# Final layer norm folded into the expert stage's block, working in place on an existing buffer

A Trainium2 kernel in raw Bass, reviewed for correctness before it was run.

## The reference

~~~python
import math
import jax, jax.numpy as jnp
from jax import lax
import numpy as np
D_MODEL = 1024
BATCH = 1
SEQ = 1024
DEPTH = 1
SSM_GROUP = 16
SSM_GROUPS = 32
SSM_WIDTH = SSM_GROUP * SSM_GROUPS
SSM_STATE = 64
HEAD_DIM = 64
HEADS_PER_GROUP = 8
ATTN_PATTERNS = ((128, 1), (512, 4), (2048, 16))
N_ATTN_GROUPS = 3
ATTN_WIDTH = HEADS_PER_GROUP * HEAD_DIM
QKV_WIDTH = N_ATTN_GROUPS * ATTN_WIDTH
QBLK = 128
IN_WIDTH = SSM_WIDTH + 3 * QKV_WIDTH + 2 * D_MODEL
SPLIT_POINTS = (SSM_WIDTH, SSM_WIDTH + QKV_WIDTH, SSM_WIDTH + 2 * QKV_WIDTH,
                SSM_WIDTH + 3 * QKV_WIDTH, SSM_WIDTH + 3 * QKV_WIDTH + D_MODEL)
N_EXPERTS = 64
TOP_K = 8
N_EXPERT_GROUPS = 8
TOPK_GROUPS = 4
EXPERT_HIDDEN = 256
SHARED_HIDDEN = 256
ROUTED_SCALE = 2.5
DISPATCH_BLK = 128
LN_EPS = 1e-5
DEEPNORM_ALPHA = (2 * DEPTH) ** 0.25
DEEPNORM_BETA = (8 * DEPTH) ** -0.25
kernel_name = "s5_dilated_attn_gated_moe_deepnorm"
def layer_norm(x, g, b):
    xf = x.astype(jnp.float32)
    mu = jnp.mean(xf, axis=-1, keepdims=True)
    var = jnp.mean(jnp.square(xf - mu), axis=-1, keepdims=True)
    y = (xf - mu) * lax.rsqrt(var + LN_EPS) * g.astype(jnp.float32) + b.astype(jnp.float32)
    return y.astype(x.dtype)
def swiglu(x, w_gate, w_up, w_down):
    return (jax.nn.silu(x @ w_gate) * (x @ w_up)) @ w_down
def s5_branch(u, lam_re, lam_im, log_dt, b_re, b_im, c_re, c_im, d_skip, w_glu):
    B, L, _ = u.shape
    f32 = jnp.float32
    lam = lax.complex(lam_re.astype(f32), lam_im.astype(f32))
    dt = jnp.exp(log_dt.astype(f32))[:, None]
    lam_bar = jnp.exp(lam * dt)
    b_bar = ((lam_bar - 1.0) / lam)[:, :, None] * lax.complex(b_re.astype(f32), b_im.astype(f32))
    c = lax.complex(c_re.astype(f32), c_im.astype(f32))
    ug = u.astype(f32).reshape(B, L, SSM_GROUPS, SSM_GROUP)
    bu = jnp.einsum('blgc,gpc->blgp', ug.astype(jnp.complex64), b_bar)
    a = jnp.broadcast_to(lam_bar, (1, L) + lam_bar.shape)
    def combine(e1, e2):
        a1, s1 = e1
        a2, s2 = e2
        return a1 * a2, a2 * s1 + s2
    _, states = lax.associative_scan(combine, (a, bu), axis=1)
    y = jnp.real(jnp.einsum('blgp,gcp->blgc', states, c)) + d_skip.astype(f32) * ug
    y = jax.nn.gelu(y.reshape(B, L, SSM_WIDTH))
    y = y * jax.nn.sigmoid(y @ w_glu.astype(f32))
    return y.astype(u.dtype)
def dilated_window_attention(q, k, v, window, dilation):
    B, L, H, Dh = q.shape
    steps = window // dilation
    n = L // dilation
    nb = -(-n // QBLK)
    pad = nb * QBLK - n
    def to_blocks(t):
        t = t.reshape(B, n, dilation, H, Dh).transpose(0, 2, 3, 1, 4)
        t = jnp.pad(t, ((0, 0), (0, 0), (0, 0), (0, pad), (0, 0)))
        return t.reshape(B, dilation, H, nb, QBLK, Dh)
    def with_prev(t):
        prev = jnp.pad(t, ((0, 0), (0, 0), (0, 0), (1, 0), (0, 0), (0, 0)))[:, :, :, :-1]
        return jnp.concatenate([prev, t], axis=4)
    qb = to_blocks(q)
    kc = with_prev(to_blocks(k))
    vc = with_prev(to_blocks(v))
    s = jnp.einsum('bdhnqc,bdhnkc->bdhnqk', qb, kc).astype(jnp.float32) * (HEAD_DIM ** -0.5)
    qi = jnp.arange(QBLK)[:, None]
    kj = jnp.arange(2 * QBLK)[None, :]
    dist = qi + QBLK - kj
    blk = jnp.arange(nb)[:, None, None]
    allowed = (dist >= 0) & (dist <= steps) & (blk * QBLK + kj - QBLK >= 0)
    s = jnp.where(allowed, s, -jnp.inf)
    m = jnp.max(s, axis=-1, keepdims=True)
    p = jnp.exp(s - m)
    denom = jnp.sum(p, axis=-1)
    o = jnp.einsum('bdhnqk,bdhnkc->bdhnqc', p, vc.astype(jnp.float32)) / denom[..., None]
    lse = m[..., 0] + jnp.log(denom)
    def from_blocks(t):
        t = t.reshape((B, dilation, H, nb * QBLK) + t.shape[5:])[:, :, :, :n]
        t = jnp.moveaxis(t, 3, 1)
        return t.reshape((B, L, H) + t.shape[4:])
    return from_blocks(o), from_blocks(lse)
def token_mixer(x, w_in, b_in, lam_re, lam_im, log_dt, b_re, b_im, c_re, c_im, d_skip,
                w_glu, w_br_ssm, w_br_attn, w_out):
    B, L, _ = x.shape
    proj = x @ w_in + b_in
    u, q, k, v, g_ssm, g_attn = jnp.split(proj, SPLIT_POINTS, axis=-1)
    y_ssm = s5_branch(u, lam_re, lam_im, log_dt, b_re, b_im, c_re, c_im, d_skip, w_glu) @ w_br_ssm
    q = q.reshape(B, L, N_ATTN_GROUPS, HEADS_PER_GROUP, HEAD_DIM)
    k = k.reshape(B, L, N_ATTN_GROUPS, HEADS_PER_GROUP, HEAD_DIM)
    v = v.reshape(B, L, N_ATTN_GROUPS, HEADS_PER_GROUP, HEAD_DIM)
    outs, lses = [], []
    for g, (window, dilation) in enumerate(ATTN_PATTERNS):
        o_g, lse_g = dilated_window_attention(q[:, :, g], k[:, :, g], v[:, :, g], window, dilation)
        outs.append(o_g)
        lses.append(lse_g)
    wts = jax.nn.softmax(jnp.stack(lses, axis=0), axis=0)
    y_attn = jnp.einsum('gblh,gblhc->blhc', wts, jnp.stack(outs, axis=0))
    y_attn = y_attn.reshape(B, L, ATTN_WIDTH).astype(x.dtype) @ w_br_attn
    merged = jax.nn.sigmoid(g_ssm) * y_ssm + jax.nn.sigmoid(g_attn) * y_attn
    return merged @ w_out
def moe_ffn(x, router_w, router_bias, w_gate, w_up, w_down, sh_gate, sh_up, sh_down):
    B, L, D = x.shape
    N = B * L
    x2 = x.reshape(N, D)
    scores = jax.nn.sigmoid((x2 @ router_w).astype(jnp.float32))
    sel = scores + router_bias.astype(jnp.float32)
    grp_score = lax.top_k(sel.reshape(N, N_EXPERT_GROUPS, N_EXPERTS // N_EXPERT_GROUPS), 2)[0].sum(-1)
    _, top_grp = lax.top_k(grp_score, TOPK_GROUPS)
    grp_mask = jax.nn.one_hot(top_grp, N_EXPERT_GROUPS).sum(axis=1) > 0
    expert_mask = jnp.repeat(grp_mask, N_EXPERTS // N_EXPERT_GROUPS, axis=1)
    _, idx = lax.top_k(jnp.where(expert_mask, sel, -jnp.inf), TOP_K)
    gates = jnp.take_along_axis(scores, idx, axis=1)
    gates = gates / jnp.sum(gates, axis=-1, keepdims=True) * ROUTED_SCALE
    nk = N * TOP_K
    flat_e = idx.reshape(nk)
    order = jnp.argsort(flat_e)
    sorted_e = flat_e[order]
    tok = (order // TOP_K).astype(jnp.int32)
    gate_sorted = gates.reshape(nk)[order]
    counts = jnp.bincount(flat_e, length=N_EXPERTS)
    start = jnp.cumsum(counts) - counts
    pad_counts = (counts + DISPATCH_BLK - 1) // DISPATCH_BLK * DISPATCH_BLK
    pad_end = jnp.cumsum(pad_counts)
    pad_start = pad_end - pad_counts
    dest = pad_start[sorted_e] + jnp.arange(nk, dtype=jnp.int32) - start[sorted_e]
    n_rows = nk + N_EXPERTS * DISPATCH_BLK
    n_blocks = n_rows // DISPATCH_BLK
    row_tok = jnp.zeros((n_rows,), jnp.int32).at[dest].set(tok)
    row_gate = jnp.zeros((n_rows,), jnp.float32).at[dest].set(gate_sorted)
    blk_e = jnp.minimum(jnp.searchsorted(pad_end, jnp.arange(n_blocks, dtype=jnp.int32) * DISPATCH_BLK,
                                         side='right'), N_EXPERTS - 1)
    def expert_block(acc, blk):
        e, rows, g = blk
        yb = swiglu(x2[rows], w_gate[e], w_up[e], w_down[e])
        return acc.at[rows].add(yb * g[:, None].astype(x2.dtype)), None
    routed, _ = lax.scan(expert_block, jnp.zeros_like(x2),
                         (blk_e, row_tok.reshape(n_blocks, DISPATCH_BLK),
                          row_gate.reshape(n_blocks, DISPATCH_BLK)))
    shared = swiglu(x2, sh_gate, sh_up, sh_down)
    return (routed + shared).reshape(B, L, D)
def setup_inputs(seed: int = 0) -> dict:
    key = jax.random.key(seed)
    ks = jax.random.split(key, 32)
    f32 = jnp.float32
    nrm = lambda k, shape, scale: jax.random.normal(k, shape, f32) * scale
    Dl = DEPTH
    lam_re = -0.5 + nrm(ks[3], (Dl, SSM_GROUPS, SSM_STATE), 0.01)
    lam_im = math.pi * jnp.arange(SSM_STATE, dtype=f32) + nrm(ks[4], (Dl, SSM_GROUPS, SSM_STATE), 0.01)
    log_dt = jax.random.uniform(ks[5], (Dl, SSM_GROUPS), f32, math.log(1e-3), math.log(1e-1))
    return {
        "x": nrm(ks[0], (BATCH, SEQ, D_MODEL), 1.0),
        "w_in": nrm(ks[1], (Dl, D_MODEL, IN_WIDTH), D_MODEL ** -0.5),
        "b_in": nrm(ks[2], (Dl, IN_WIDTH), 0.02),
        "ssm_lam_re": lam_re,
        "ssm_lam_im": lam_im,
        "ssm_log_dt": log_dt,
        "ssm_b_re": nrm(ks[6], (Dl, SSM_GROUPS, SSM_STATE, SSM_GROUP), (2 * SSM_GROUP) ** -0.5),
        "ssm_b_im": nrm(ks[7], (Dl, SSM_GROUPS, SSM_STATE, SSM_GROUP), (2 * SSM_GROUP) ** -0.5),
        "ssm_c_re": nrm(ks[8], (Dl, SSM_GROUPS, SSM_GROUP, SSM_STATE), (2 * SSM_STATE) ** -0.5),
        "ssm_c_im": nrm(ks[9], (Dl, SSM_GROUPS, SSM_GROUP, SSM_STATE), (2 * SSM_STATE) ** -0.5),
        "ssm_d": nrm(ks[10], (Dl, SSM_GROUPS, SSM_GROUP), 1.0),
        "w_glu": nrm(ks[11], (Dl, SSM_WIDTH, SSM_WIDTH), SSM_WIDTH ** -0.5),
        "w_br_ssm": nrm(ks[12], (Dl, SSM_WIDTH, D_MODEL), SSM_WIDTH ** -0.5 * DEEPNORM_BETA),
        "w_br_attn": nrm(ks[13], (Dl, ATTN_WIDTH, D_MODEL), ATTN_WIDTH ** -0.5 * DEEPNORM_BETA),
        "w_out": nrm(ks[14], (Dl, D_MODEL, D_MODEL), D_MODEL ** -0.5 * DEEPNORM_BETA),
        "ln1_g": 1.0 + nrm(ks[15], (Dl, D_MODEL), 0.02),
        "ln1_b": nrm(ks[16], (Dl, D_MODEL), 0.02),
        "router_w": nrm(ks[17], (Dl, D_MODEL, N_EXPERTS), D_MODEL ** -0.5),
        "router_bias": nrm(ks[18], (Dl, N_EXPERTS), 0.01),
        "exp_w_gate": nrm(ks[19], (Dl, N_EXPERTS, D_MODEL, EXPERT_HIDDEN), D_MODEL ** -0.5),
        "exp_w_up": nrm(ks[20], (Dl, N_EXPERTS, D_MODEL, EXPERT_HIDDEN), D_MODEL ** -0.5),
        "exp_w_down": nrm(ks[21], (Dl, N_EXPERTS, EXPERT_HIDDEN, D_MODEL), EXPERT_HIDDEN ** -0.5 * DEEPNORM_BETA),
        "sh_w_gate": nrm(ks[22], (Dl, D_MODEL, SHARED_HIDDEN), D_MODEL ** -0.5),
        "sh_w_up": nrm(ks[23], (Dl, D_MODEL, SHARED_HIDDEN), D_MODEL ** -0.5),
        "sh_w_down": nrm(ks[24], (Dl, SHARED_HIDDEN, D_MODEL), SHARED_HIDDEN ** -0.5 * DEEPNORM_BETA),
        "ln2_g": 1.0 + nrm(ks[25], (Dl, D_MODEL), 0.02),
        "ln2_b": nrm(ks[26], (Dl, D_MODEL), 0.02),
    }
def reference(x, w_in, b_in, ssm_lam_re, ssm_lam_im, ssm_log_dt, ssm_b_re, ssm_b_im, ssm_c_re, ssm_c_im,
              ssm_d, w_glu, w_br_ssm, w_br_attn, w_out, ln1_g, ln1_b, router_w, router_bias,
              exp_w_gate, exp_w_up, exp_w_down, sh_w_gate, sh_w_up, sh_w_down, ln2_g, ln2_b):
    for l in range(DEPTH):
        mix = token_mixer(x, w_in[l], b_in[l], ssm_lam_re[l], ssm_lam_im[l], ssm_log_dt[l],
                          ssm_b_re[l], ssm_b_im[l], ssm_c_re[l], ssm_c_im[l], ssm_d[l],
                          w_glu[l], w_br_ssm[l], w_br_attn[l], w_out[l])
        x = layer_norm(DEEPNORM_ALPHA * x + mix, ln1_g[l], ln1_b[l])
        ffn = moe_ffn(x, router_w[l], router_bias[l], exp_w_gate[l], exp_w_up[l], exp_w_down[l],
                      sh_w_gate[l], sh_w_up[l], sh_w_down[l])
        x = layer_norm(DEEPNORM_ALPHA * x + ffn, ln2_g[l], ln2_b[l])
    return x
_drawn_inputs = setup_inputs
def setup_inputs(seed=0):
    import zlib
    import numpy as np
    out = dict(_drawn_inputs(seed))
    spreads = {}
    factors = {'b_in': 3.845,
     'ssm_lam_re': 64.0,
     'ssm_lam_im': 25.8,
     'ssm_log_dt': 29.304,
     'ssm_b_re': 33.632,
     'ssm_b_im': 36.944,
     'ssm_c_re': 36.496,
     'ssm_c_im': 34.4,
     'ln2_g': 7.869,
     'ln2_b': 7.862}
    for name, (base, spread) in spreads.items():
        noise = np.random.default_rng([zlib.crc32(name.encode()), seed]).standard_normal(out[name].shape)
        drawn = base * np.exp(spread * noise) if base else spread * noise
        out[name] = __import__('jax').numpy.asarray(drawn.astype(out[name].dtype))
    for name, factor in factors.items():
        out[name] = (out[name] * factor).astype(out[name].dtype)
    return out
~~~

## The kernel before

This version passed the check below.

Parts that the change does not touch are left out, as marked.

~~~python
from contextlib import ExitStack
import numpy as np
import concourse.bass as bass
from concourse import mybir
F32 = mybir.dt.float32
F32R = mybir.dt.float32r
BF16 = mybir.dt.bfloat16
FP16 = mybir.dt.float16
I32 = mybir.dt.int32
ALU = mybir.AluOpType
ACT = mybir.ActivationFunctionType
AX = mybir.AxisListType
P = 128
D = 1024
L = 1024
KD = D // P
NT = L // P
SSM_W, SSM_C, SSM_G, SSM_N = 512, 16, 32, 64
PAIRS = SSM_G // 2
T = 8
NCH = L // T
KP0 = (T - 1) * SSM_C
NG, NH, DH = 3, 8, 64
HP = NH // 2
QKV = NG * NH * DH
IN_W = SSM_W + 3 * QKV + 2 * D
C_Q, C_K, C_V, C_GS, C_GA = SSM_W, SSM_W + QKV, SSM_W + 2 * QKV, SSM_W + 3 * QKV, SSM_W + 3 * QKV + D
NB_COL = IN_W // P
ROW = DH + 2
NE, EH = 64, 256
TOPK = 8
CAP = 160
REST = CAP - P
NEG = -1.0e30
ROUND = 1.5 * 2.0 ** 23
ALPHA = 2.0 ** 0.25
LN_EPS = 1e-5
LO = 2.0 ** -3
# ... lines 39 to 59 left out
class Memory:
    def __init__(self, nc, stack):
        self.nc, self.stack, self.sems = nc, stack, []
        stack.callback(self.clear)
# ... lines 64 to 67 left out
    def sb(self, name, shape, dt=F32):
        return self.stack.enter_context(self.nc.sbuf_tensor(name, shape, dt))
    def ps(self, name, shape, dt=F32):
        return self.stack.enter_context(self.nc.psum_tensor(name, shape, dt))
    def sem(self, name):
        self.sems.append(self.nc.alloc_semaphore(name))
# ... lines 74 to 189 left out
class FirstWeights:
    RAW, WR, TURNS = 3, 2, NG * HP
    def __init__(self, m, io):
        self.raw = m.sb("w_raw_first", [P, 2048])
        self.hi, self.lo = m.sb("w_hi_first", [P, 1024], F32R), m.sb("w_lo_first", [P, 1024], F32R)
# ... lines 195 to 204 left out
    def columns(self, n):
        which, h = n % 2, n // 2
        return self.w_d[:, :, (C_Q, C_K)[which] + P * h:(C_Q, C_K)[which] + P * h + P]
    def load(self, sp):
        sp.dma_start(self.qk_raw, self.columns(0)).then_inc(self.ld_qk, 16)
        sp.dma_start(self.k_first, self.columns(1)).then_inc(self.ld_k0, 16)
        for n in range(self.RAW):
            sp.dma_start(self.v_raw[:, n, :], self.w_d[:, n, C_V:C_V + 512]).then_inc(self.ld_v[n], 16)
    def split_hi(self, act):
        act.wait_ge(self.ld_qk, 16)
        act.activation(self.q_hi, self.qk_raw, ACT.Copy, scale=-LO).then_inc(self.hi_made, 1)
    def split_lo(self, dve):
        dve.wait_ge(self.hi_made, 1)
        dve.scalar_tensor_tensor(out=self.q_lo, in0=self.qk_raw, scalar=-LO, in1=self.q_hi.bitcast(F32),
                                 op0=ALU.mult, op1=ALU.subtract).then_inc(self.lo_made, 1)
def mixer_input(nc, m, cst, io, xT_hi, xT_lo, keep, scr, first):
    with ExitStack() as stack:
        a = Memory(nc, stack)
        x_tok = keep["x_tok"]
        RAW, WR = 4, 2
# ... lines 225 to 274 left out
        TURNS = SSM_G // 4
# ... lines 276 to 280 left out
        N_PAR = 4
# ... lines 282 to 314 left out
        with nc.Block() as block:
            @block.sync
            def _(sp):
# ... lines 318 to 341 left out
                sp.wait_ge(zero_ready, 1)
                sp.dma_start(scr["k_pad"][:, :, 0:KP0], zeros[0:SSM_C, 0:KP0].unsqueeze(1).broadcast_to((SSM_C, SSM_G, KP0))).then_inc(stored, 16)
                for g2 in range(2):
                    rows = slice(64 * g2, 64 * g2 + 64)
                    sp.dma_start(scr["c_op"][rows, :, P * (1 - g2):P * (1 - g2) + P], zeros[rows, :].unsqueeze(1).broadcast_to((64, 2 * PAIRS, P))
                                 ).then_inc(stored, 16)
                sp.wait_ge(cpow_ready, 1)
                for g2 in range(2):
                    rows = slice(64 * g2, 64 * g2 + 64)
                    sp.dma_start(scr["c_op"][rows, :, P * g2:P * g2 + P],
                                 c_pow[rows, :, :, 1:T + 1, :].rearrange("p r a t c -> p (r a) (t c)")).then_inc(stored, 16)
                sp.wait_ge(kd_ready, 1)
                sp.dma_start(scr["k_pad"][:, :, KP0:KP0 + P], k_resp[:, :, :]).then_inc(first.k_pad_stored, 16)
                sp.wait_ge(stored, 16 * 5)
            @block.gpsimd
            def _(pool):
# ... lines 358 to 370 left out
            def _(pe):
                pe.wait_ge(cst["ident_ready"], 1)
                for s in range(NT):
                    pe.wait_ge(ld_x[s], 16)
# ... lines 375 to 476 left out
            def _(dve):
# ... lines 478 to 494 left out
                for n in range(WR, 2 * KD):
# ... lines 496 to 500 left out
                    if n == KD - 4:
                        dve.wait_ge(den_ready, 1)
                        dve.reciprocal(rden[:, :], scratch[:, 11, :]).then_inc(rden_ready, 1)
                    if n == KD + 1:
                        for s in range(2, 4):
# ... lines 506 to 516 left out
                def stage(it, first=False):
                    if not first:
                        dve.wait_ge(turned, it)
                    J = (P, 2, T, SSM_C)
# ... lines 521 to 555 left out
class LateBuffers:
    def __init__(self, nc):
        with ExitStack() as stack:
            t = Memory(nc, stack)
# ... lines 560 to 587 left out
def attention(nc, m, cst, io, xT_hi, xT_lo, keep, scr, first, late, merged):
    with ExitStack() as stack:
        a = Memory(nc, stack)
        RAW, WR = 3, 2
        NBLK, NU, TURNS = 8, 16, NG * HP
        GU = NU * HP
# ... lines 594 to 630 left out
        HALVES = 2 * HP
        s5_op = first.v_raw[:, :, :].rearrange("p a b -> p (a b)").rearrange("p (j n) -> p j n", j=2)
        PAIR_AT = (7, 15, 19, 23, 27, 31, 33, 36, 38, 41, 44, 46, 49, 51, 53, 55)
        LATE = 16 * (HP - 1)
# ... lines 635 to 725 left out
        def sp_store(sp, g, hp, half):
# ... lines 727 to 733 left out
            else:
                dst = rows.rearrange("(p b) c -> p b c", b=8)[:, 4 * half:4 * half + 4, cols]
            sp.dma_start(dst, src).then_inc(stored[half], 16)
        def sp_turn(sp, h):
            for half in range(2):
# ... lines 739 to 746 left out
        def act_split(act, n):
# ... lines 748 to 752 left out
            if h:
                act.wait_ge(proj_done, 4 * (h - 1) + 2 * which + 2)
            act.activation(qk_hi[which], raw_of(n), ACT.Copy, scale=1.0 if which else -LO).then_inc(qk_hi_made, 1)
        def dve_split(dve, n):
            which = n % 2
# ... lines 758 to 781 left out
        def act_high(act, h, which, half):
# ... lines 783 to 790 left out
            for h2 in range(2):
                rows = rows_of(h2)
                act.activation(half_out(two[h2][rows, :], g, half), half_in(ps_p[rows, half, :], g), ACT.Identity,
                               bias=bias_of(which, h, rows)).then_inc(proj_hi, 1)
        def dve_low(dve, h, which, half):
            n, g, par = 4 * h + 2 * which + half, h // HP, h % 2
# ... lines 797 to 847 left out
        EARLY = 3
# ... lines 849 to 875 left out
        def dve_max(dve, w):
            h, blk, h2 = unit(w)
            g, n = h // HP, width(w)
            if w % NU % 8 == 0 and 0 < h <= 2 * HP:
                dve.wait_ge(stored[w % NU // 8], 16 * h)
            elif w % NU % 8 == 0 and h:
                dve.wait_ge(o_used, 2 * (h - 2 * HP - 1) + w % NU // 8 + 1)
# ... lines 883 to 887 left out
            dve.tensor_tensor_reduce(out=probs[:, w % 2, 0:n], in0=ps_st[:, w % 2, 0:n], in1=mask, scale=1.0, scalar=-4.0 * NEG,
                                     op0=ALU.add, op1=ALU.min, accum_out=o_stage[:, blk, at:at + 1]).then_inc(m_ready, 1)
        def dve_turned(dve, w):
            n = width(w)
# ... lines 892 to 931 left out
        def act_exp(act, w):
# ... lines 933 to 935 left out
            act.activation(probs[:, w % 2, 0:n], probs[:, w % 2, 0:n], ACT.Exp, scale=-1.0,
                           bias=o_stage[:, blk, at + 1:at + 2],
                           accum_out=o_stage[:, blk, at:at + 1]).then_inc(p_ready, 1)
        def act_turned(act, w):
            n = width(w)
# ... lines 941 to 974 left out
        def sp_load_prev(sp, n):
# ... lines 976 to 980 left out
            for g in range(NG - 1):
                for j in range(2):
                    sp.wait_ge(stored[j], 16 * (HP * g + hp + 1))
                sp.dma_start(late.prev[:, n % 2, :, g, :],
                             scr["att"][g].rearrange("(p s) c -> p s c", s=NT)[:, 4 * half:4 * half + 4, 2 * ROW * hp:2 * ROW * hp + 2 * ROW]
# ... lines 986 to 1035 left out
        def dve_shift(dve, ch, n):
# ... lines 1037 to 1043 left out
            ch(dve.tensor_tensor(shift[:, :, 0:2], before, low.unsqueeze(2).broadcast_to((P, 4, 2, 2)), ALU.subtract))
            dve.tensor_tensor(shift[:, :, 2], own, low, ALU.subtract).then_inc(shift_ready, 1)
        def act_shift(act, n):
            shift, raised, _, _, _, _ = weights(n)
            act.wait_ge(shift_ready, n + 1)
            if n:
                act.wait_ge(wts_ready, n)
            act.activation(raised.rearrange("p b g h -> p (b g h)"), shift.rearrange("p b g h -> p (b g h)"), ACT.Exp, scale=-1.0).then_inc(exp_ready, 1)
        def dve_weights(dve, ch, n):
            hp, half, units = half_of(n)
# ... lines 1054 to 1078 left out
        LAST_ORDER = (0, 1, 2, 3)
        NAMES = ("gs", "ga", "bs", "ba")
        KS, BANK = (KD, KD, 4, 4), (6, 4, 2, 0)
# ... lines 1082 to 1139 left out
        def dve_glu(dve, k):
            dve.wait_ge(glu_hi_made, k + 1)
            dve.tensor_tensor(late.glu_lo[:, k, :], late.glu_raw[k], late.glu_hi[:, k, :].bitcast(F32), ALU.subtract).then_inc(glu_lo_made, 1)
        def load(sp, w, j):
            sp.dma_start(raw[w], src[w](j)).then_inc(ld_m[w], 16)
        def sp_load_y(sp, i):
# ... lines 1146 to 1244 left out
        def act_gate(act, w, j, h):
            act.wait_ge(done[w], 2 * j + h + 1)
            act.activation(sig[:, w, half(h)], bank(BANK[w] + h), ACT.Sigmoid, bias=bias[:, w:w + 1]).then_inc(sig_made[w], 1)
        def act_turn(act, j, more):
            act.wait_ge(gate_bias_ready, j + 1)
# ... lines 1250 to 1352 left out
        with nc.Block() as block:
# ... lines 1354 to 1426 left out
            def _(pool):
# ... lines 1428 to 1449 left out
                gate_bias = keep["bias_T"][:, C_GS // P:C_GS // P + 2 * KD].rearrange("p (w j) -> p w j", w=2)
                pool.tensor_copy(late.bias[:, :], gate_bias[:, :, 0]).then_inc(gate_bias_ready, 1)
                with pool.Fori(1, KD) as j:
                    pool.wait_ge(sig_made[0], 2 * j)
                    pool.wait_ge(sig_made[1], 2 * j)
                    pool.tensor_copy(late.bias[:, :].unsqueeze(2), gate_bias[:, :, bass.ds(j, 1)]).then_inc(gate_bias_ready, 1)
def by_row(t):
    return t.rearrange("p (q k) -> p q k", k=KD)
def by_chunk(t):
    return t.rearrange("p (k q) -> p q k", k=KD)
class ItemRows:
    def __init__(self, m, merged, scr):
        flat = merged[:, :, :].rearrange("p a b -> p (a b)")
        self.pos_m = flat[:, 4096:4608].rearrange("p (s e) -> p s e", s=NT)
# ... lines 1464 to 1544 left out
def project_and_route(nc, m, cst, io, merged, it, scr):
    with ExitStack() as stack:
# ... lines 1547 to 1559 left out
        SHARES = (4, 5, 0, 1, 2, 3, 6, 7)
# ... lines 1561 to 1574 left out
        SUM, NEG_MEAN, SQUARES, ROOT, SCALE, EPS = range(6)
        cell = lambda s, j: agg[:, s, j:j + 1]
        W = (P, NT, NE)
# ... lines 1578 to 1592 left out
        NX = (L - 1) // CAP
# ... lines 1594 to 1627 left out
        with nc.Block() as block:
            @block.sync
            def _(sp):
                def load_x(s):
                    sp.dma_start(rows(s), x_d[:, s, :]).then_inc(ld_x[slot_of[s]], 16)
                for j in range(KD):
# ... lines 1634 to 1636 left out
                    if j == 1:
                        sp.dma_start(r_raw[:, :, :], by_k("router_w")).then_inc(ld_r, 16)
                        sp.dma_start(bias[:, :], io["router_bias"].broadcast_to((P, NE))).then_inc(ld_b, 16)
                        sp.dma_start(raw[0], by_k("sh_w_gate")).then_inc(ld_sh[0], 16)
                        for t, src in ((gain, io["ln1_g"]), (shift, io["ln1_b"])):
# ... lines 1642 to 1648 left out
                for s in range(NT):
                    sp.wait_ge(ready, s + 1)
                    sp.dma_start(x1_d[:, s, :], x1_of(s)).then_inc(stored[s % 4], 16)
                    if s in (0, 1):
                        load_x(s + 4)
# ... lines 1654 to 1665 left out
                def load_back(i):
                    sp.wait_ge(stored[SHARES[i] % 4], 16 * (1 + SHARES[i] // 4))
                    sp.dma_start(back[slot_at(i)], x1_d[:, SHARES[i], :]).then_inc(ld_back[slot_at(i)], 16)
                sp.wait_ge(sh_lo_made, 3)
# ... lines 1670 to 1674 left out
                for i in range(NT):
                    sp.wait_ge(acc_ready, i + 1)
                    sp.dma_start(acc_d[:, SHARES[i], :], acc[acc_at(i)]).then_inc(acc_out[acc_at(i)], 16)
                    if i < 4:
                        load_back(i + 4)
# ... lines 1680 to 1723 left out
            def _(pe):
# ... lines 1725 to 1731 left out
                def turn_rows(n):
                    s, half = divmod(n, 2)
                    if half == 0:
                        pe.wait_ge(ready, s + 1)
                    if n >= 2:
                        pe.wait_ge(x_lo_made, n - 1)
# ... lines 1738 to 1830 left out
            def _(act):
                for j in range(KD):
                    act.activation(tiles_of(act_hi[:, j, :]), tokens_of(merged[:, j, :]), ACT.Copy).then_inc(mh, 1)
                    act.wait_ge(ld_w[j % 2], 16 * (j // 2 + 1))
                    act.activation(w_hi[:, j, :], w_raw[:, j % 2, :], ACT.Copy).then_inc(wh, 1)
                act.wait_ge(ld_r, 16)
                act.activation(r_hi[:, :, :], r_raw[:, :, :], ACT.Copy).then_inc(r_hi_made, 1)
                act.wait_ge(eps_ready, 1)
                def statistics(s):
                    act.wait_ge(read, s + 1)
                    if s:
                        act.wait_ge(squared, s)
                    act.activation(junk[:, :], rows(s), ACT.Copy, accum_out=cell(s, SUM)).then_inc(summed, 1)
                    act.wait_ge(summed, s + 1)
                    act.activation(cell(s, NEG_MEAN), cell(s, SUM), ACT.Copy, scale=-1.0 / D).then_inc(centred, 1)
                    act.wait_ge(centred, s + 1)
                    act.activation(junk[:, :], rows(s), ACT.Square, bias=cell(s, NEG_MEAN), accum_out=cell(s, SQUARES)).then_inc(squared, 1)
                    act.wait_ge(squared, s + 1)
                    act.activation(cell(s, ROOT), cell(s, SQUARES), ACT.Sqrt, bias=cell(0, EPS), scale=1.0 / D).then_inc(root, 1)
                def rows_hi(s):
                    for n in (2 * s, 2 * s + 1):
# ... lines 1852 to 1873 left out
                act.wait_ge(logits_done, 1)
                act.wait_ge(centred, NT)
                act.wait_ge(ready, 7)
                act.activation(logits_T[:, 0:512], ps_l[0:NE, 0, :], ACT.Copy).then_inc(logits_copied, 1)
                rows_hi(7)
# ... lines 1879 to 1882 left out
                for j in range(4):
                    act.wait_ge(stored[j], 32)
                act.activation(score, ps_r, ACT.Sigmoid).then_inc(score_ready, 1)
                for n in range(4):
# ... lines 1887 to 1895 left out
            def _(dve):
                ch, chi = Chain(dve, dve_sem), Chain(dve, dve_idx_sem)
                tt, ts = dve.tensor_tensor, dve.tensor_scalar
                dve.memset(cell(0, EPS), LN_EPS).then_inc(eps_ready, 1)
                for j in range(KD):
                    dve.wait_ge(mh, j + 1)
                    tt(tiles_of(act_lo[:, j, :]), tokens_of(merged[:, j, :]), tiles_of(act_hi[:, j, :]).bitcast(F32), ALU.subtract).then_inc(ml, 1)
                    dve.wait_ge(wh, j + 1)
                    tt(w_lo[:, j, :], w_raw[:, j % 2, :], w_hi[:, j, :].bitcast(F32), ALU.subtract).then_inc(wl, 1)
# ... lines 1905 to 1912 left out
                def normal(s):
                    dve.wait_ge(centred, s + 1)
                    if s == 0:
                        dve.wait_ge(ld_rows, 32)
                    dve.wait_ge(squared, s + 1)
                    ch(dve.scalar_tensor_tensor(out=rows(s), in0=rows(s), scalar=cell(s, NEG_MEAN), in1=gain[:, :], op0=ALU.add, op1=ALU.mult))
                    dve.wait_ge(root, s + 1)
                    ch.do(dve.reciprocal(cell(s, SCALE), cell(s, ROOT)))
                    if s >= 4:
                        dve.wait_ge(stored[s % 4], 16)
                        dve.wait_ge(turned, 2 * (s - 4) + 2)
                    dve.scalar_tensor_tensor(out=by_chunk(x1_of(s)), in0=by_row(rows(s)), scalar=cell(s, SCALE), in1=by_row(shift[:, :]),
                                             op0=ALU.mult, op1=ALU.add).then_inc(ready, 1)
                def rows_lo(s):
                    for n in (2 * s, 2 * s + 1):
# ... lines 1928 to 1979 left out
                G = (P, NT, 8, 8)
# ... lines 1981 to 2057 left out
                add_share(2)
                add_share(3)
                it.indices(dve, chi, ps_it, 1, 1)
                it.select(dve, chi, 2)
                for s in range(4, NT):
                    add_share(s)
def load_weights(sp, io, it, n, j, which):
    e = sp.value_load(it.item_e[0:1, bass.ds(n, 1)], min_val=0, max_val=NE - 1)
    src = [io["exp_w_gate"][0].rearrange("e (q k) n -> q e (k n)", k=KD), io["exp_w_up"][0].rearrange("e (q k) n -> q e (k n)", k=KD)]
    for w in range(2):
        if w in which:
            sp.dma_start(it.raw[j][w].unsqueeze(1), src[w][:, bass.ds(e, 1), :]).then_inc(it.ld[j][w], 16)
    down = it.raw[j][2].rearrange("p (c n) -> p c n", c=2)
    if 2 in which:
        sp.dma_start(down.unsqueeze(1), io["exp_w_down"][0].rearrange("e (c p) n -> p e c n", p=P)[:, bass.ds(e, 1), :, :]).then_inc(it.ld[j][2], 16)
def experts(nc, m, cst, io, scr, it, ln2):
    with ExitStack() as stack:
        a = Memory(nc, stack)
        QD = D // 4
        GATE, UP, DOWN = range(3)
        raw, x_main, x_rest, idx, gate_new, ld, gathered = it.raw, it.x_main, it.x_rest, it.idx, it.gate_new, it.ld, it.gathered
        hi = [a.sb(f"w_hi_{j}", [P, 2048], F32R) for j in range(2)]
        lo = [a.sb(f"w_lo_{j}", [P, 2048], F32R) for j in range(2)]
        xT = a.sb("xe", [P, KD, CAP])
        silu, h = a.sb("e_silu", [P, 2, CAP]), a.sb("e_h", [P, 2, CAP])
        h_hi, h_lo = a.sb("e_h_hi", [P, 2, P], F32R), a.sb("e_h_lo", [P, 2, P], F32R)
        y_main = [a.sb(f"y_main_{j}", [P, D]) for j in range(2)]
        y_rest = [a.sb(f"y_rest_{j}", [P, QD]) for j in range(2)]
        gate = [a.sb(f"gate_{j}", [P, 2]) for j in range(2)]
        out_idx = [a.sb(f"out_idx_{j}", [P, 2], I32) for j in range(2)]
        ps_gu = a.ps("ps_gu", [P, 4, 512])
        ps_t = a.ps("ps_xt", [P, 512])
        ps_y = a.ps("ps_ye", [P, 3, 512])
        ps_it = ps_t[:, 2 * P:2 * P + 16]
        (hi_made, lo_made, gu_done, silu_made, h_ready, h_hi_made, h_made, turned, x_by_act, x_by_dve, y_done, y_evac, idx_kept, dve_idx_sem) = (
            a.sem("ex_" + n) for n in
            ("hi", "lo", "gu", "silu", "h", "h_hi", "h_lo", "turned", "x_act", "x_dve", "y_done", "y_evac", "idx_kept", "dve_idx"))
        scattered = [a.sem("scattered_0"), a.sem("scattered_1")]
        ident = cst["ident"]
        src = [io["exp_w_gate"][0].rearrange("e (q k) n -> q e (k n)", k=KD),
               io["exp_w_up"][0].rearrange("e (q k) n -> q e (k n)", k=KD),
               io["exp_w_down"][0].rearrange("e (c p) n -> p e c n", p=P)]
        by_quarter = lambda t: t.rearrange("t (q c) -> (t q) c", q=4)
        acc_rows = (scr["acc"], by_quarter(scr["acc"]))
        w3 = lambda t: t.rearrange("p (k n) -> p k n", k=KD)
        d3 = lambda t: t.rearrange("p (c n) -> p c n", c=2)
        piece_of = lambda t, piece: t[:, 1024 * piece:1024 * piece + 1024]
        def rows_piece(b):
            if b < 2:
                return xT[:, 4 * b:4 * b + 4, 0:P], ps_gu[:, b, :].rearrange("p (k t) -> p k t", k=4)
            return (xT[:, :, P:CAP].rearrange("p (q c) t -> p c q t", c=2),
                    ps_t[:, 0:2 * P].rearrange("p (c q t) -> p c q t", c=2, q=4))
        with nc.Block() as block:
            @block.sync
            def _(sp):
                def load(n, j):
                    e = sp.value_load(it.item_e[0:1, bass.ds(n, 1)], min_val=0, max_val=NE - 1)
                    for w in range(3):
                        if w < DOWN:
                            sp.wait_ge(gu_done, 4 * (n - 2) + 2 * w + 2)
                        if w == DOWN:
                            sp.wait_ge(lo_made, 2 * (n - 2) + 2)
                            sp.wait_ge(y_done, 3 * (n - 2) + 1)
                        if w == DOWN:
                            sp.dma_start(d3(raw[j][w]).unsqueeze(1), src[w][:, bass.ds(e, 1), :, :]).then_inc(ld[j][w], 16)
                        else:
                            sp.dma_start(raw[j][w].unsqueeze(1), src[w][:, bass.ds(e, 1), :]).then_inc(ld[j][w], 16)
                loops = sp.value_load(it.loops[0:1, 0:1], min_val=NE // 2 - 1, max_val=57)
                with sp.Fori(1, loops + 1) as i:
                    for j in range(2):
                        load(2 * i + j, j)
                for name, row in (("gain", io["ln2_g"]), ("shift", io["ln2_b"])):
                    sp.dma_start(ln2[name][:, :], row.broadcast_to((P, D))).then_inc(ln2["loaded"], 16)
            @block.gpsimd
            def _(pool):
                def hold(sem, value):
                    it.hold(pool, sem, value)
                def turn(n, j, ahead1, ahead2, pair):
                    if ahead2:
                        hold(turned, 3 * n + 3)
                        it.gather(pool, n + 2, j)
                    hold(scattered[1 - j], 32 * (pair + j))
                    for c, y in ((1, y_rest[j]), (0, y_main[j])):
                        hold(y_evac, 3 * n + (1 if c else 3))
                        pool.indirect_dma_start(out=acc_rows[c], out_offset=bass.IndirectOffsetOnAxis(ap=out_idx[j][:, c:c + 1], axis=0),
                                                in_=y[:, :], in_offset=None, compute_op=ALU.add).then_inc(scattered[j], 16)
                for s in range(4):
                    hold(it.acc_out[s], 32)
                loops = pool.value_load(it.loops[0:1, 0:1], min_val=NE // 2 - 1, max_val=57)
# ... lines 2147 to 2151 left out
                for j in range(2):
                    pool.wait_ge(scattered[j], 32 * (loops + 1))
            @block.tensor
            def _(pe):
# ... lines 2156 to 2164 left out
                def turn(n, j, ahead1, ahead2, pair):
# ... lines 2166 to 2170 left out
                    for w in (GATE, UP):
                        pe.wait_ge(ld[j][w], 16 * (pair + 1))
                        for c in range(2):
                            for k in range(KD):
# ... lines 2175 to 2181 left out
                    pe.wait_ge(h_ready, 2 * n + 2)
                    pe.wait_ge(ld[j][DOWN], 16 * (pair + 1))
                    pe.wait_ge(y_evac, 3 * n)
                    for c in range(2):
# ... lines 2186 to 2205 left out
            def _(act):
                def split_hi(j, uses):
                    act.wait_ge(ld[j][DOWN], 16 * uses)
                    for piece in range(2):
                        act.activation(piece_of(hi[j], piece), piece_of(raw[j][DOWN], piece), ACT.Copy).then_inc(hi_made, 1)
# ... lines 2211 to 2215 left out
                def turn(n, j, ahead1, ahead2, pair):
# ... lines 2217 to 2224 left out
                    act.wait_ge(idx_kept, n + 1)
                    act.wait_ge(scattered[j], 32 * pair)
                    act.wait_ge(y_done, 3 * n + 1)
                    act.activation(y_rest[j][:, :], ps_y[:, 2, 0:QD], ACT.Copy, scale=gate[j][:, 1:2]).then_inc(y_evac, 1)
                    for half in range(2):
                        act.wait_ge(y_done, 3 * n + half + 2)
                        act.activation(y_main[j][:, 512 * half:512 * half + 512], ps_y[:, half, :], ACT.Copy,
                                       scale=gate[j][:, 0:1]).then_inc(y_evac, 1)
                rows(0)
                split_hi(0, 1)
                loops = act.value_load(it.loops[0:1, 0:1], min_val=NE // 2 - 1, max_val=57)
                with act.Fori(0, loops) as i:
                    for j in range(2):
                        turn(2 * i + j, j, True, True, i)
                turn(2 * loops, 0, True, False, loops)
                turn(2 * loops + 1, 1, False, False, loops)
            @block.vector
            def _(dve):
                tt = dve.tensor_tensor
                chi = Chain(dve, dve_idx_sem)
                def split_lo(n, j):
                    for piece in range(2):
                        dve.wait_ge(hi_made, 2 * n + piece + 1)
                        tt(piece_of(lo[j], piece), piece_of(raw[j][DOWN], piece), piece_of(hi[j], piece).bitcast(F32),
                           ALU.subtract).then_inc(lo_made, 1)
                def rows(n):
                    dve.wait_ge(turned, 3 * n + 2)
                    out, in_ = rows_piece(1)
                    dve.tensor_copy(out, in_).then_inc(x_by_dve, 1)
                def keep(n, j, pair):
                    dve.wait_ge(scattered[j], 32 * pair)
                    dve.wait_ge(it.idx_made, n + 1)
                    dve.tensor_copy(out_idx[j][:, :], idx[j][:, :])
# ... lines 2258 to 2274 left out
                        split_lo(n + 1, 1 - j)
                    for c in range(2):
                        hidden(n, c)
                    if ahead1:
                        rows(n + 1)
                rows(0)
                split_lo(0, 0)
                loops = dve.value_load(it.loops[0:1, 0:1], min_val=NE // 2 - 1, max_val=57)
                with dve.Fori(0, loops) as i:
                    chi.loop(i, 14)
                    for j in range(2):
                        turn(2 * i + j, j, True, True, i)
                chi.end_loop(loops)
                turn(2 * loops, 0, True, False, loops)
                turn(2 * loops + 1, 1, False, False, loops)
def output_norm(nc, m, scr, ln2, out):
    with ExitStack() as stack:
        a = Memory(nc, stack)
        rows = a.sb("ln2_rows", [P, NT, D])
        result = a.sb("ln2_out", [P, NT, D])
        junk = a.sb("ln2_junk", [P, D])
        stats = a.sb("ln2_stats", [P, 2, 6])
        agg = a.sb("ln2_agg", [P, NT, 8])
        SUM, NEG_MEAN, SQUARES, ROOT, SCALE, EPS = range(6)
        part = lambda s, j: agg[:, s, j:j + 1]
        ld = [a.sem(f"ld_acc{s}") for s in range(NT)]
        eps_ready, first_var, summed, centred, squared, root, ready, stored = (
            a.sem("ln2_" + n) for n in ("eps", "first_var", "summed", "centred", "squared", "root", "ready", "stored"))
        dve_sem = a.sem("ln2_dve_ch")
        acc_d = scr["acc"][0:L, :].rearrange("(p s) d -> p s d", s=NT)
        out_d = out[0].rearrange("(p s) d -> p s d", s=NT)
        with nc.Block() as block:
            @block.sync
            def _(sp):
                for s in range(NT):
                    sp.dma_start(rows[:, s, :], acc_d[:, s, :]).then_inc(ld[s], 16)
                for s in range(NT):
                    sp.wait_ge(ready, s + 1)
                    sp.dma_start(out_d[:, s, :], result[:, s, :]).then_inc(stored, 16)
                sp.wait_ge(stored, 16 * NT)
            @block.scalar
            def _(act):
                act.wait_ge(eps_ready, 1)
                def total(s):
                    act.wait_ge(ld[s], 16)
                    if s > 1:
                        act.wait_ge(squared, s - 1)
                    act.activation(junk[:, :], rows[:, s, :], ACT.Copy, accum_out=part(s, SUM)).then_inc(summed, 1)
                def centre(s):
                    act.wait_ge(summed, s)
                    act.activation(part(s, NEG_MEAN), part(s, SUM), ACT.Copy, scale=-1.0 / D).then_inc(centred, 1)
                def squares(s):
                    act.wait_ge(centred, s)
                    act.activation(junk[:, :], rows[:, s, :], ACT.Square, bias=part(s, NEG_MEAN), accum_out=part(s, SQUARES)).then_inc(squared, 1)
                def root_of(s):
                    if s:
                        act.wait_ge(squared, s)
                        act.activation(part(s, ROOT), part(s, SQUARES), ACT.Sqrt, bias=part(0, EPS), scale=1.0 / D).then_inc(root, 1)
                    else:
                        act.wait_ge(first_var, 1)
                        act.activation(part(s, ROOT), part(s, SQUARES), ACT.Sqrt, bias=part(0, EPS)).then_inc(root, 1)
                for s in range(1, NT):
                    total(s)
                    if s == 1:
                        root_of(0)
                    centre(s)
                    squares(s)
                    root_of(s)
            @block.vector
            def _(dve):
                ch = Chain(dve, dve_sem)
                dve.memset(part(0, EPS), LN_EPS).then_inc(eps_ready, 1)
                dve.wait_ge(ld[0], 16)
                for h in range(2):
                    ch(dve.bn_stats(stats[:, h, :], rows[:, 0, 512 * h:512 * h + 512]))
                ch.sync()
                ch.do(dve.bn_aggr(agg[:, 0, 6:8], stats[:, :, :]))
                ch(dve.tensor_scalar(part(0, NEG_MEAN), agg[:, 0, 6:7], -1.0, 0.0, ALU.mult, ALU.add))
                dve.tensor_copy(part(0, SQUARES), agg[:, 0, 7:8]).then_inc(first_var, 1)
                ch.sync()
                dve.wait_ge(ln2["loaded"], 32)
                for s in range(NT):
                    if s:
                        dve.wait_ge(centred, s)
                    ch(dve.scalar_tensor_tensor(out=result[:, s, :], in0=rows[:, s, :], scalar=part(s, NEG_MEAN),
                                                in1=ln2["gain"][:, :], op0=ALU.add, op1=ALU.mult))
                    dve.wait_ge(root, s + 1)
                    ch.do(dve.reciprocal(part(s, SCALE), part(s, ROOT)))
                    dve.scalar_tensor_tensor(out=result[:, s, :], in0=result[:, s, :], scalar=part(s, SCALE),
                                             in1=ln2["shift"][:, :], op0=ALU.mult, op1=ALU.add).then_inc(ready, 1)
def hybrid_layer(nc, io, scr, out):
    with ExitStack() as stack:
        m = Memory(nc, stack)
        cst, cst["write"] = constants(nc, m)
        merged = m.sb("merged", [P, KD, L])
        with ExitStack() as mixer:
            a = Memory(nc, mixer)
            keep = {"bias_T": a.sb("bias_T", [P, NB_COL]), "ut_all": merged[:, 0:4, :].rearrange("p a b -> p (a b)")}
            keep["u_tok"] = merged[:, 4:8, :].rearrange("p a (b c) -> p (a b) c", b=2)
            keep["x_tok"] = merged[:, :, :]
            with ExitStack() as branches:
                b = Memory(nc, branches)
                xT_hi, xT_lo = b.sb("xT_hi", [P, KD, L], F32R), b.sb("xT_lo", [P, KD, L], F32R)
                late = LateBuffers(nc)
                keep["states"] = b.sb("states", [P, 2, PAIRS, NCH + 1])
                keep["scan_fac"] = b.sb("scan_fac", [P, 2, 2 * PAIRS])
                with ExitStack() as opening:
                    o = Memory(nc, opening)
                    first = FirstWeights(o, io)
                    mixer_input(nc, o, cst, io, xT_hi, xT_lo, keep, scr, first)
                    attention(nc, o, cst, io, xT_hi, xT_lo, keep, scr, first, late, merged)
        it = ItemRows(m, merged, scr)
        project_and_route(nc, m, cst, io, merged, it, scr)
        ln2 = {"gain": m.sb("ln2_gain", [P, D]), "shift": m.sb("ln2_shift", [P, D]), "loaded": m.sem("ln2_loaded")}
        experts(nc, m, cst, io, scr, it, ln2)
        output_norm(nc, m, scr, ln2, out)
def kernel(**inputs):
    import concourse.bacc as _bacc
    from concourse.bass_utils import run_bass_kernel_spmd as _run
    nc = _bacc.Bacc("TRN2", target_bir_lowering=False, num_devices=1)
    arrays, io = {}, {}
    for name, value in inputs.items():
        arr = np.ascontiguousarray(value)
        arrays["in_" + name] = arr
        io[name] = nc.dram_tensor("in_" + name, arr.shape, mybir.dt.from_np(arr.dtype), kind="ExternalInput").ap()
    out = nc.dram_tensor("out_0", (1, L, D), F32, kind="ExternalOutput").ap()
    scr = {"c_op": nc.dram_tensor("scr_c_op", (P, 2 * PAIRS, 2 * P), F32).ap(),
           "k_op": nc.dram_tensor("scr_k_op", (P, SSM_G, P), F32).ap(),
           "k_pad": nc.dram_tensor("scr_k_pad", (SSM_C, SSM_G, KP0 + P), F32).ap(),
           "att": nc.dram_tensor("scr_att", (NG - 1, L, NH * ROW), F32).ap(),
           "y": nc.dram_tensor("scr_y", (L, NH * DH), F32).ap(),
           "x1": nc.dram_tensor("scr_x1", (L + CAP, D), F32).ap(),
           "acc": nc.dram_tensor("scr_acc", (L + CAP, D), F32).ap()}
# ... lines 2408 to 2411 left out
~~~

## The change

The closing layer norm used to run in its own block after the experts, with separate row, result and scratch buffers. The change turns it into an `OutputNorm` class whose load, store, statistics and apply steps are appended to the sync, scalar and vector streams of the expert block, so no block boundary separates the last scatter from the first row load. Rows are loaded into `merged`, normalised in place and stored from there, and the first expert's gather buffer `x_main[0]` takes the unused full-width output of the statistics passes. The sync engine waits for both scatter semaphores before it reads the accumulator back.

~~~diff
--- before.py
+++ after.py
@@ -2069,9 +2069,9 @@
             sp.dma_start(it.raw[j][w].unsqueeze(1), src[w][:, bass.ds(e, 1), :]).then_inc(it.ld[j][w], 16)
     down = it.raw[j][2].rearrange("p (c n) -> p c n", c=2)
     if 2 in which:
         sp.dma_start(down.unsqueeze(1), io["exp_w_down"][0].rearrange("e (c p) n -> p e c n", p=P)[:, bass.ds(e, 1), :, :]).then_inc(it.ld[j][2], 16)
-def experts(nc, m, cst, io, scr, it, ln2):
+def experts(nc, m, cst, io, scr, it, ln2, merged, out):
     with ExitStack() as stack:
         a = Memory(nc, stack)
         QD = D // 4
         GATE, UP, DOWN = range(3)
@@ -2092,8 +2092,9 @@
         (hi_made, lo_made, gu_done, silu_made, h_ready, h_hi_made, h_made, turned, x_by_act, x_by_dve, y_done, y_evac, idx_kept, dve_idx_sem) = (
             a.sem("ex_" + n) for n in
             ("hi", "lo", "gu", "silu", "h", "h_hi", "h_lo", "turned", "x_act", "x_dve", "y_done", "y_evac", "idx_kept", "dve_idx"))
         scattered = [a.sem("scattered_0"), a.sem("scattered_1")]
+        norm = OutputNorm(a, merged, x_main[0], scr, ln2, out)
         ident = cst["ident"]
         src = [io["exp_w_gate"][0].rearrange("e (q k) n -> q e (k n)", k=KD),
                io["exp_w_up"][0].rearrange("e (q k) n -> q e (k n)", k=KD),
                io["exp_w_down"][0].rearrange("e (c p) n -> p e c n", p=P)]
@@ -2127,8 +2128,12 @@
                     for j in range(2):
                         load(2 * i + j, j)
                 for name, row in (("gain", io["ln2_g"]), ("shift", io["ln2_b"])):
                     sp.dma_start(ln2[name][:, :], row.broadcast_to((P, D))).then_inc(ln2["loaded"], 16)
+                for j in range(2):
+                    sp.wait_ge(scattered[j], 32 * (loops + 1))
+                norm.load(sp)
+                norm.store(sp)
             @block.gpsimd
             def _(pool):
                 def hold(sem, value):
                     it.hold(pool, sem, value)
@@ -2237,8 +2242,9 @@
                     for j in range(2):
                         turn(2 * i + j, j, True, True, i)
                 turn(2 * loops, 0, True, False, loops)
                 turn(2 * loops + 1, 1, False, False, loops)
+                norm.statistics(act)
             @block.vector
             def _(dve):
                 tt = dve.tensor_tensor
                 chi = Chain(dve, dve_idx_sem)
@@ -2286,83 +2292,79 @@
                         turn(2 * i + j, j, True, True, i)
                 chi.end_loop(loops)
                 turn(2 * loops, 0, True, False, loops)
                 turn(2 * loops + 1, 1, False, False, loops)
-def output_norm(nc, m, scr, ln2, out):
-    with ExitStack() as stack:
-        a = Memory(nc, stack)
-        rows = a.sb("ln2_rows", [P, NT, D])
-        result = a.sb("ln2_out", [P, NT, D])
-        junk = a.sb("ln2_junk", [P, D])
-        stats = a.sb("ln2_stats", [P, 2, 6])
-        agg = a.sb("ln2_agg", [P, NT, 8])
-        SUM, NEG_MEAN, SQUARES, ROOT, SCALE, EPS = range(6)
-        part = lambda s, j: agg[:, s, j:j + 1]
-        ld = [a.sem(f"ld_acc{s}") for s in range(NT)]
-        eps_ready, first_var, summed, centred, squared, root, ready, stored = (
-            a.sem("ln2_" + n) for n in ("eps", "first_var", "summed", "centred", "squared", "root", "ready", "stored"))
-        dve_sem = a.sem("ln2_dve_ch")
-        acc_d = scr["acc"][0:L, :].rearrange("(p s) d -> p s d", s=NT)
-        out_d = out[0].rearrange("(p s) d -> p s d", s=NT)
-        with nc.Block() as block:
-            @block.sync
-            def _(sp):
-                for s in range(NT):
-                    sp.dma_start(rows[:, s, :], acc_d[:, s, :]).then_inc(ld[s], 16)
-                for s in range(NT):
-                    sp.wait_ge(ready, s + 1)
-                    sp.dma_start(out_d[:, s, :], result[:, s, :]).then_inc(stored, 16)
-                sp.wait_ge(stored, 16 * NT)
-            @block.scalar
-            def _(act):
-                act.wait_ge(eps_ready, 1)
-                def total(s):
-                    act.wait_ge(ld[s], 16)
-                    if s > 1:
-                        act.wait_ge(squared, s - 1)
-                    act.activation(junk[:, :], rows[:, s, :], ACT.Copy, accum_out=part(s, SUM)).then_inc(summed, 1)
-                def centre(s):
-                    act.wait_ge(summed, s)
-                    act.activation(part(s, NEG_MEAN), part(s, SUM), ACT.Copy, scale=-1.0 / D).then_inc(centred, 1)
-                def squares(s):
-                    act.wait_ge(centred, s)
-                    act.activation(junk[:, :], rows[:, s, :], ACT.Square, bias=part(s, NEG_MEAN), accum_out=part(s, SQUARES)).then_inc(squared, 1)
-                def root_of(s):
-                    if s:
-                        act.wait_ge(squared, s)
-                        act.activation(part(s, ROOT), part(s, SQUARES), ACT.Sqrt, bias=part(0, EPS), scale=1.0 / D).then_inc(root, 1)
-                    else:
-                        act.wait_ge(first_var, 1)
-                        act.activation(part(s, ROOT), part(s, SQUARES), ACT.Sqrt, bias=part(0, EPS)).then_inc(root, 1)
-                for s in range(1, NT):
-                    total(s)
-                    if s == 1:
-                        root_of(0)
-                    centre(s)
-                    squares(s)
-                    root_of(s)
-            @block.vector
-            def _(dve):
-                ch = Chain(dve, dve_sem)
-                dve.memset(part(0, EPS), LN_EPS).then_inc(eps_ready, 1)
-                dve.wait_ge(ld[0], 16)
-                for h in range(2):
-                    ch(dve.bn_stats(stats[:, h, :], rows[:, 0, 512 * h:512 * h + 512]))
-                ch.sync()
-                ch.do(dve.bn_aggr(agg[:, 0, 6:8], stats[:, :, :]))
-                ch(dve.tensor_scalar(part(0, NEG_MEAN), agg[:, 0, 6:7], -1.0, 0.0, ALU.mult, ALU.add))
-                dve.tensor_copy(part(0, SQUARES), agg[:, 0, 7:8]).then_inc(first_var, 1)
-                ch.sync()
-                dve.wait_ge(ln2["loaded"], 32)
-                for s in range(NT):
-                    if s:
-                        dve.wait_ge(centred, s)
-                    ch(dve.scalar_tensor_tensor(out=result[:, s, :], in0=rows[:, s, :], scalar=part(s, NEG_MEAN),
-                                                in1=ln2["gain"][:, :], op0=ALU.add, op1=ALU.mult))
-                    dve.wait_ge(root, s + 1)
-                    ch.do(dve.reciprocal(part(s, SCALE), part(s, ROOT)))
-                    dve.scalar_tensor_tensor(out=result[:, s, :], in0=result[:, s, :], scalar=part(s, SCALE),
-                                             in1=ln2["shift"][:, :], op0=ALU.mult, op1=ALU.add).then_inc(ready, 1)
+                norm.apply(dve)
+class OutputNorm:
+    def __init__(self, m, merged, junk, scr, ln2, out):
+        self.rows, self.junk, self.ln2 = merged, junk, ln2
+        self.stats, self.agg = m.sb("ln2_stats", [P, 2, 6]), m.sb("ln2_agg", [P, NT, 8])
+        self.ld = [m.sem(f"ld_acc{s}") for s in range(NT)]
+        self.eps_ready, self.first_var, self.summed, self.centred, self.squared, self.root, self.ready, self.stored, self.dve_sem = (
+            m.sem("ln2_" + n) for n in ("eps", "first_var", "summed", "centred", "squared", "root", "ready", "stored", "dve_ch"))
+        self.acc_d = scr["acc"][0:L, :].rearrange("(p s) d -> p s d", s=NT)
+        self.out_d = out[0].rearrange("(p s) d -> p s d", s=NT)
+    SUM, NEG_MEAN, SQUARES, ROOT, SCALE, EPS = range(6)
+    def part(self, s, j):
+        return self.agg[:, s, j:j + 1]
+    def load(self, sp):
+        for s in range(NT):
+            sp.dma_start(self.rows[:, s, :], self.acc_d[:, s, :]).then_inc(self.ld[s], 16)
+    def store(self, sp):
+        for s in range(NT):
+            sp.wait_ge(self.ready, s + 1)
+            sp.dma_start(self.out_d[:, s, :], self.rows[:, s, :]).then_inc(self.stored, 16)
+        sp.wait_ge(self.stored, 16 * NT)
+    def statistics(self, act):
+        part, rows, junk = self.part, self.rows, self.junk
+        act.wait_ge(self.eps_ready, 1)
+        def total(s):
+            act.wait_ge(self.ld[s], 16)
+            if s > 1:
+                act.wait_ge(self.squared, s - 1)
+            act.activation(junk, rows[:, s, :], ACT.Copy, accum_out=part(s, self.SUM)).then_inc(self.summed, 1)
+        def centre(s):
+            act.wait_ge(self.summed, s)
+            act.activation(part(s, self.NEG_MEAN), part(s, self.SUM), ACT.Copy, scale=-1.0 / D).then_inc(self.centred, 1)
+        def squares(s):
+            act.wait_ge(self.centred, s)
+            act.activation(junk, rows[:, s, :], ACT.Square, bias=part(s, self.NEG_MEAN), accum_out=part(s, self.SQUARES)).then_inc(self.squared, 1)
+        def root_of(s):
+            if s:
+                act.wait_ge(self.squared, s)
+                act.activation(part(s, self.ROOT), part(s, self.SQUARES), ACT.Sqrt, bias=part(0, self.EPS), scale=1.0 / D).then_inc(self.root, 1)
+            else:
+                act.wait_ge(self.first_var, 1)
+                act.activation(part(s, self.ROOT), part(s, self.SQUARES), ACT.Sqrt, bias=part(0, self.EPS)).then_inc(self.root, 1)
+        for s in range(1, NT):
+            total(s)
+            if s == 1:
+                root_of(0)
+            centre(s)
+            squares(s)
+            root_of(s)
+    def apply(self, dve):
+        part, rows, ln2 = self.part, self.rows, self.ln2
+        ch = Chain(dve, self.dve_sem)
+        dve.memset(part(0, self.EPS), LN_EPS).then_inc(self.eps_ready, 1)
+        dve.wait_ge(self.ld[0], 16)
+        for h in range(2):
+            ch(dve.bn_stats(self.stats[:, h, :], rows[:, 0, 512 * h:512 * h + 512]))
+        ch.sync()
+        ch.do(dve.bn_aggr(self.agg[:, 0, 6:8], self.stats[:, :, :]))
+        ch(dve.tensor_scalar(part(0, self.NEG_MEAN), self.agg[:, 0, 6:7], -1.0, 0.0, ALU.mult, ALU.add))
+        dve.tensor_copy(part(0, self.SQUARES), self.agg[:, 0, 7:8]).then_inc(self.first_var, 1)
+        ch.sync()
+        dve.wait_ge(ln2["loaded"], 32)
+        for s in range(NT):
+            if s:
+                dve.wait_ge(self.squared, s)
+            ch(dve.scalar_tensor_tensor(out=rows[:, s, :], in0=rows[:, s, :], scalar=part(s, self.NEG_MEAN),
+                                        in1=ln2["gain"][:, :], op0=ALU.add, op1=ALU.mult))
+            dve.wait_ge(self.root, s + 1)
+            ch.do(dve.reciprocal(part(s, self.SCALE), part(s, self.ROOT)))
+            dve.scalar_tensor_tensor(out=rows[:, s, :], in0=rows[:, s, :], scalar=part(s, self.SCALE),
+                                     in1=ln2["shift"][:, :], op0=ALU.mult, op1=ALU.add).then_inc(self.ready, 1)
 def hybrid_layer(nc, io, scr, out):
     with ExitStack() as stack:
         m = Memory(nc, stack)
         cst, cst["write"] = constants(nc, m)
@@ -2385,10 +2387,9 @@
                     attention(nc, o, cst, io, xT_hi, xT_lo, keep, scr, first, late, merged)
         it = ItemRows(m, merged, scr)
         project_and_route(nc, m, cst, io, merged, it, scr)
         ln2 = {"gain": m.sb("ln2_gain", [P, D]), "shift": m.sb("ln2_shift", [P, D]), "loaded": m.sem("ln2_loaded")}
-        experts(nc, m, cst, io, scr, it, ln2)
-        output_norm(nc, m, scr, ln2, out)
+        experts(nc, m, cst, io, scr, it, ln2, merged, out)
 def kernel(**inputs):
     import concourse.bacc as _bacc
     from concourse.bass_utils import run_bass_kernel_spmd as _run
     nc = _bacc.Bacc("TRN2", target_bir_lowering=False, num_devices=1)
~~~

## The check

The check is the build for the chip, then a run in the instruction-level simulator with its race detector on. The run must end, and the outputs must be finite and agree with the reference within bounds. The ways it can end:

A. it passes
B. a data race: two accesses to the same memory (SBUF, PSUM or DRAM) that nothing orders, a PSUM bank conflict among them
C. a semaphore race: a wait that different increments can meet, or an increment or clear that is not ordered with a wait and can change what the wait sees
D. deadlock or hang: instructions wait on each other for ever, whether the build finds the cycle, the simulator stops, or the run times out
E. NaN or inf turns up in an output or on the way
F. wrong values: finite, but they differ from the reference by more than the check allows
G. a read of memory that was never written or still holds another tile's data, or an access out of bounds
H. the build refuses the kernel: no space, an operand or instruction that the hardware rules do not allow, or a check of the builder such as low-precision accumulation
I. the chip stops the program with an error

## The review, before the run

**Accumulator in DRAM.** The block boundary used to order the scatter-adds before the row loads. Now SP does, with `sp.wait_ge(scattered[j], 32 * (loops + 1))` for both `j`. Each turn issues two scatters of 16 on `scattered[j]`. Each `j` has `loops` turns in the loop plus one after it, which gives 32·(loops+1). The wait is for the full count, so no subset of increments can satisfy it. Pool already waits on the same expression.

**`merged` as the row buffer.** This is the riskiest reuse, because `ItemRows` keeps tables such as `pos_m = flat[:, 4096:4608]` there, and rows 0..7 cover all 8192 floats.
- Each engine reads `it.loops` before its own turns. SP reads `it.item_e` in its own stream, before the wait.
- The final scatters wait on `y_evac` 3n+1 and 3n+3. ACT raises these after `y_done`, and PE raises `y_done` after `h_ready`, the weights and the gathered rows.
- Table work runs ahead of the items. The last two turns have `ahead2` False, so any surplus selection precedes later vector instructions on this chain.
- Each engine's compute instructions complete in order. The passing code relies on this in `dve_shift`, where only the second of two writes raises `shift_ready`. Table accesses are therefore finished when SP passes its waits.
- Any weight DMA into a slice of `merged` was consumed through `ld` before the final scatter.

**`x_main[0]` as junk.** Its last use is the transpose for item 2·loops, which lies upstream of the last scatter. ACT first writes junk in `total(1)`, after `ld[1]`, so after SP's waits. Within the norm, `total(s)` waits for `squared >= s-1`, and `squares(s)` follows `summed` and `centred`. Each junk rewrite is therefore ordered. The remaining condition is that `x_main[0]` lies outside `merged`; otherwise ACT would overwrite a loaded row. That definition is not shown. The constructor takes the two as separate buffers, which suggests they are disjoint.

**In-place rows.** The old code wrote to `result`, so waiting on `centred` was enough. Now DVE overwrites `rows[:, s, :]`, which ACT reads twice. The wait became `dve.wait_ge(self.squared, s)`. `squares` starts at s=1, so `squared` equals s exactly when row s has been read by both passes. Row 0 is read only by DVE's `bn_stats`, ordered by the chain. The second `scalar_tensor_tensor` follows `ch.do(reciprocal)`, the same form as `normal(s)`. SP stores row s only after `ready >= s+1`, and nothing writes it again.

**Counts.**
- `root`: row 0 raises it to 1, row s to s+1; the wait is s+1.
- `ld[s]`: one DMA of 16 each.
- `ln2["loaded"]`: two DMAs, wait 32.
- `stored`: eight DMAs, wait 128.
- Nine semaphore names unpack into nine attributes.

**Deadlock.** SP issues all expert loads and the gain and shift loads before it waits for scatters, and no scatter needs SP afterwards. ACT waits for `eps_ready`, which DVE raises after its turns; those turns need nothing from ACT's norm. `root_of(0)` needs `first_var`, which needs only `ld[0]`. No cycle exists.

**Space and shapes.** `merged` is [128, 8, 1024], which matches NT and D. New SBUF is 48 + 256 bytes per partition, and about 68 KiB of the old stage's buffers goes away. PSUM use is unchanged. `junk` is passed without `[:, :]`, which needs `x_main[0]` to be an access pattern, as `it.raw` entries are, and of width 1024.

**Uninitialised reads and numerics.** Every row is fully loaded before use. The statistics columns are written before they are read. The arithmetic is unchanged.

**Least trust:** the placement of `x_main[0]` relative to `merged`, then any unsignalled Pool access inside `it.hold`.

A 80%, B 10%, C 1%, D 2%, E 1%, F 2%, G 1%, H 2%, I 1%.
Forecast: A.

## The result

The version passed the check. It also gave the right result on a Trainium2 chip.

## Which parts matter

Each of these was run through the same check:

- the change without its part at lines 2131 to 2131 (from `@block.gpsimd`) of the kernel before: deadlocked ("DeadlockException: Deadlock detected! / simulate(): machine quiescent with 18 timeline(s) still parked — deadlock: /   core 0 I-12509: parked on DeviceAcquire { device: Engine { engine: Activation, component: WAIT_STAGE }, role: OTHER, parts: DeviceParts { mask: 65535, mode: 0 } }")

## Why

The norm now shares the experts' block, so orderings that the block boundary gave must come from semaphores.

**Accumulator in DRAM.** Pool's scatter-adds write `scr["acc"]`, and SP loads rows from it. SP waits with `sp.wait_ge(scattered[j], 32 * (loops + 1))` before `norm.load(sp)`. Each turn issues two scatters of 16 on its `scattered[j]`. Each `j` has `loops` looped turns and one after the loop, so the wait needs every increment. The Trainium skill, page "DMA: Bandwidth & Descriptors", says that a DMA reading what an earlier one wrote must wait on that DMA's completion semaphore. With `32 * loops`, the last item of each `j` would be unordered with the loads (not run).

**The SP part as a whole.** The run without the part before `@block.gpsimd` removed the scatter waits, the loads and the stores together, and it deadlocked.
- In code order, SP then ends after the gain and shift loads.
- ACT, after its last turn, passes `eps_ready`, which DVE raises before its own wait. ACT then reaches `act.wait_ge(self.ld[s], 16)` for s = 1.
- DVE reaches `dve.wait_ge(self.ld[0], 16)`.

Only `norm.load` raises the norm's `ld`, so nothing remains to release either engine. The message names an Activation `WAIT_STAGE`, which fits. The run shows that the part is needed as the supplier of `ld`. It does not test the two scatter waits on their own.

**In-place rows.** The old code wrote a separate `result`, so DVE could start row s once `centred` reached s. Now DVE overwrites a row that ACT reads in `total(s)` and `squares(s)`. The new line `dve.wait_ge(self.squared, s)` holds it back until both reads are done. `squares` starts at s = 1, so `squared` is s exactly when row s has been through both passes. It also implies that NEG_MEAN is ready, because `squares(s)` itself waits for `centred`. Keeping the old wait would have let DVE overwrite the row during the Square pass (not run). Row 0 is read for statistics only by DVE, and `ch.sync()` stands before its overwrite. SP stores row s after `ready` reaches s + 1, and nothing writes the row afterwards.

**`x_main[0]` as scratch.** Its last gathered item, 2·loops, is consumed upstream of that item's scatter. SP waits for the scatter, then raises `ld[1]`, and only then does ACT write `junk`. Inside the norm, the waits on `squared`, `summed` and `centred` order one scratch write after another.

**`merged` as the row buffer.** `ItemRows` keeps tables in it. SP's own reads of `it.item_e` precede its waits in its stream. The other engines' item work feeds the scatters that SP waits for or, like a surplus selection, precedes vector instructions that do. Parts of `it`, and parts of the turns, are left out above. For those, the clean pass under the race detector and the right values are the evidence.

**Counts.** `root` is 1 after row 0 and s + 1 after row s. `ln2["loaded"]` gets two increments of 16 against a wait of 32. `stored` gets eight against 128.

**Not settled.** The definitions of `x_main` and `Chain` are left out above. The pass makes it very likely that `x_main[0]` lies outside `merged`, since scratch writes over loaded rows would race or spoil values. No run isolates the `squared` wait, the scatter waits or the choice of scratch. Nothing shown measures whether the change saves time.

## On a chip

Nothing shown says how far the simulator checks that consecutive dependent vector instructions are held apart: the Trainium skill, page "VectorE: DVE Perf Modes", says a same-engine read-after-write without a semaphore can read stale data on trn2. The `Chain` calls appear to be there for that, but their body is left out above. This version also gave the right result on a Trainium2 chip, which shows right values for that run, not that the instructions were held apart; no timing is shown.

## The review in hindsight

The forecast was right. Two steps decided it. The review counted 32·(loops+1) on each `scattered[j]` against the SP waits that replace the block boundary. It also saw that the move from `centred` to `squared` is what makes the in-place overwrite safe. Its deadlock trace followed `eps_ready`, `first_var` and the scatter waits; it took the `ld` increments from SP for granted, and the run without the SP part shows that they are needed.

Two supporting remarks are weaker than they read. "about 68 KiB of the old stage's buffers goes away" does not make room for the expert stage: those buffers were allocated in `output_norm`, after the stack in `experts` had been unwound. What counts there is that the stage grows by 304 bytes per partition of data, and the build accepted that.

The in-order argument from `dve_shift` is also loose. The first of its two writes goes through `ch(...)`, whose body is left out, so that code alone cannot show that in-order completion was relied on.

The review was fair in ranking the placement of `x_main[0]` as the place of least trust, since its definition is not shown.

## What to carry to other kernels

When a stage is folded into the block before it, list each memory that crossed the old boundary and find the explicit wait that now orders it, with its full count over every trip. Check also that each appended wait has its supplier, whether in its own stream or in another: leaving out the SP part here stopped the whole program. When a separate output becomes an in-place write, the writer's wait must cover the last read of the old data, not just the arrival of the value it needs.
